# Semaphore waits in the retrieval stage's Vector engine loop, with a small marker write added after them

A Trainium2 kernel in raw Bass, reviewed for correctness before it was run.

## The reference

~~~python
import math
import jax, jax.numpy as jnp
from jax import lax
import numpy as np
D_MODEL = 1024
BATCH = 1
SEQ = 1024
DEPTH = 1
D_MIX = D_MODEL
ATTN_HEADS = 8
HEAD_DIM = 64
D_ATTN = ATTN_HEADS * HEAD_DIM
SGU_GROUPS = 4
SGU_CH = 128
D_SGU = SGU_GROUPS * SGU_CH
D_IN_PROJ = 3 * D_ATTN + 2 * D_SGU
CHUNK = 128
DILATED = ((128, 1), (512, 4), (2048, 16))
BLK = 128
NUM_BUCKETS = 32
MAX_DISTANCE = 2048
PEER_HEADS = 8
PEER_KEYS = 128
PEER_EXPERTS = PEER_KEYS * PEER_KEYS
PEER_D_KEY = 256
PEER_TOPK = 16
PEER_CHUNK = 128
EPS = 1e-6
NEG = -1e30
kernel_name = "hymba_sgu_dilated_attn_peer_layer"
def _rms(x, w):
    xf = x.astype(jnp.float32)
    y = xf * lax.rsqrt(jnp.mean(xf * xf, axis=-1, keepdims=True) + EPS)
    return (y * w.astype(jnp.float32)).astype(x.dtype)
def _t5_bucket(dist):
    max_exact = NUM_BUCKETS // 2
    d_f = jnp.maximum(dist, max_exact).astype(jnp.float32)
    large = max_exact + (jnp.log(d_f / max_exact) / math.log(MAX_DISTANCE / max_exact)
                         * (NUM_BUCKETS - max_exact)).astype(jnp.int32)
    large = jnp.minimum(large, NUM_BUCKETS - 1)
    return jnp.where(dist < max_exact, dist, large)
def _dilated_window_attention(q, k, v, rel_bias, window, dil):
    b, s, h, dh = q.shape
    w_sub = window // dil
    assert w_sub <= BLK
    L = s // dil
    nblk = -(-L // BLK)
    Lp = nblk * BLK
    def to_res(t):
        return t.reshape(b, L, dil, h, dh).transpose(0, 2, 1, 3, 4).reshape(b * dil, L, h, dh)
    qr, kr, vr = to_res(q), to_res(k), to_res(v)
    qb = jnp.pad(qr, ((0, 0), (0, Lp - L), (0, 0), (0, 0))).reshape(b * dil, nblk, BLK, h, dh)
    def kv_blocks(t):
        tp = jnp.pad(t, ((0, 0), (BLK, Lp - L), (0, 0), (0, 0))).reshape(b * dil, nblk + 1, BLK, h, dh)
        return jnp.concatenate([tp[:, :-1], tp[:, 1:]], axis=2)
    kb, vb = kv_blocks(kr), kv_blocks(vr)
    logits = jnp.einsum('bnqhd,bnkhd->bnhqk', qb, kb).astype(jnp.float32) * (HEAD_DIM ** -0.5)
    qi = jnp.arange(BLK)[:, None]
    kj = jnp.arange(2 * BLK)[None, :]
    rel = BLK + qi - kj
    bias = rel_bias[_t5_bucket(jnp.maximum(rel, 0) * dil)]
    logits = logits + bias.transpose(2, 0, 1).astype(jnp.float32)[None, None]
    kpos = jnp.arange(nblk)[:, None, None] * BLK - BLK + kj[None]
    valid = (rel >= 0)[None] & (rel <= w_sub)[None] & (kpos >= 0)
    logits = jnp.where(valid[None, :, None], logits, NEG)
    m = jnp.max(logits, axis=-1, keepdims=True)
    p = jnp.exp(logits - m)
    denom = jnp.sum(p, axis=-1, keepdims=True)
    o = jnp.einsum('bnhqk,bnkhd->bnqhd', p, vb.astype(jnp.float32)) / denom.transpose(0, 1, 3, 2, 4)
    lse = (m + jnp.log(denom))[..., 0].transpose(0, 1, 3, 2)
    o = o.reshape(b * dil, Lp, h, dh)[:, :L].reshape(b, dil, L, h, dh).transpose(0, 2, 1, 3, 4).reshape(b, s, h, dh)
    lse = lse.reshape(b * dil, Lp, h)[:, :L].reshape(b, dil, L, h).transpose(0, 2, 1, 3).reshape(b, s, h)
    return o, lse
def _spatial_gating(u, va, norm_w, w_s, b_s):
    b, s, _ = u.shape
    nc = s // CHUNK
    u = u.reshape(b, nc, CHUNK, SGU_GROUPS, SGU_CH)
    va = _rms(va.reshape(b, nc, CHUNK, SGU_GROUPS, SGU_CH), norm_w)
    w_masked = w_s * jnp.tril(jnp.ones((CHUNK, CHUNK), w_s.dtype))[None]
    spatial = jnp.einsum('gts,bnsgc->bntgc', w_masked, va) + b_s.T[None, None, :, :, None]
    return (u * spatial).reshape(b, s, D_SGU)
def _peer(xn, w_query, keys1, keys2, u_tab, v_tab):
    b, s, d = xn.shape
    t = b * s
    half = PEER_D_KEY // 2
    xf = xn.reshape(t, d)
    q = (xf @ w_query).reshape(t, PEER_HEADS, PEER_D_KEY)
    s1 = jnp.einsum('thd,hkd->thk', q[..., :half], keys1).astype(jnp.float32)
    s2 = jnp.einsum('thd,hkd->thk', q[..., half:], keys2).astype(jnp.float32)
    v1, i1 = lax.top_k(s1, PEER_TOPK)
    v2, i2 = lax.top_k(s2, PEER_TOPK)
    cand = (v1[..., :, None] + v2[..., None, :]).reshape(t, PEER_HEADS, PEER_TOPK * PEER_TOPK)
    cidx = (i1[..., :, None] * PEER_KEYS + i2[..., None, :]).reshape(t, PEER_HEADS, PEER_TOPK * PEER_TOPK)
    best, pos = lax.top_k(cand, PEER_TOPK)
    idx = jnp.take_along_axis(cidx, pos, axis=-1)
    gate = jax.nn.softmax(best, axis=-1)
    n_chunks = t // PEER_CHUNK
    n_sel = PEER_HEADS * PEER_TOPK
    def expert_block(args):
        xc, ic, gc = args
        u = jnp.take(u_tab, ic, axis=0)
        act = jax.nn.gelu(jnp.einsum('cd,ced->ce', xc, u).astype(jnp.float32))
        vv = jnp.take(v_tab, ic, axis=0)
        return jnp.einsum('ce,ced->cd', gc * act, vv.astype(jnp.float32)).astype(xc.dtype)
    y = lax.map(expert_block, (xf.reshape(n_chunks, PEER_CHUNK, d),
                               idx.reshape(n_chunks, PEER_CHUNK, n_sel),
                               gate.reshape(n_chunks, PEER_CHUNK, n_sel)))
    return y.reshape(b, s, d)
def setup_inputs(seed: int = 0) -> dict:
    key = jax.random.key(seed)
    ks = jax.random.split(key, 20)
    f32 = jnp.float32
    nrm = lambda k, shape, scale: jax.random.normal(k, shape, f32) * scale
    gain = lambda k, shape: 1.0 + 0.05 * jax.random.normal(k, shape, f32)
    return {
        "x": nrm(ks[0], (BATCH, SEQ, D_MODEL), 1.0),
        "ln1_w": gain(ks[1], (DEPTH, D_MODEL)),
        "w_in": nrm(ks[2], (DEPTH, D_MODEL, D_IN_PROJ), D_MODEL ** -0.5),
        "q_norm_w": gain(ks[3], (DEPTH, HEAD_DIM)),
        "k_norm_w": gain(ks[4], (DEPTH, HEAD_DIM)),
        "sgu_norm_w": gain(ks[5], (DEPTH, SGU_GROUPS, SGU_CH)),
        "sgu_w": nrm(ks[6], (DEPTH, SGU_GROUPS, CHUNK, CHUNK), CHUNK ** -0.5),
        "sgu_b": gain(ks[7], (DEPTH, SGU_GROUPS, CHUNK)),
        "mix_norm_w": gain(ks[8], (DEPTH, D_MIX)),
        "w_out": nrm(ks[9], (DEPTH, D_MIX, D_MODEL), D_MIX ** -0.5),
        "ln2_w": gain(ks[10], (DEPTH, D_MODEL)),
        "peer_w_query": nrm(ks[11], (DEPTH, D_MODEL, PEER_HEADS * PEER_D_KEY), D_MODEL ** -0.5),
        "peer_keys1": nrm(ks[12], (DEPTH, PEER_HEADS, PEER_KEYS, PEER_D_KEY // 2), (PEER_D_KEY // 2) ** -0.5),
        "peer_keys2": nrm(ks[13], (DEPTH, PEER_HEADS, PEER_KEYS, PEER_D_KEY // 2), (PEER_D_KEY // 2) ** -0.5),
        "peer_u": nrm(ks[14], (DEPTH, PEER_EXPERTS, D_MODEL), D_MODEL ** -0.5),
        "peer_v": nrm(ks[15], (DEPTH, PEER_EXPERTS, D_MODEL), D_MODEL ** -0.5),
        "rel_bias": nrm(ks[16], (NUM_BUCKETS, ATTN_HEADS), 0.1),
    }
def reference(x, ln1_w, w_in, q_norm_w, k_norm_w, sgu_norm_w, sgu_w, sgu_b, mix_norm_w, w_out,
              ln2_w, peer_w_query, peer_keys1, peer_keys2, peer_u, peer_v, rel_bias):
    b, s, _ = x.shape
    for l in range(DEPTH):
        h = _rms(x, ln1_w[l])
        proj = h @ w_in[l]
        q = proj[..., 0:D_ATTN].reshape(b, s, ATTN_HEADS, HEAD_DIM)
        k = proj[..., D_ATTN:2 * D_ATTN].reshape(b, s, ATTN_HEADS, HEAD_DIM)
        v = proj[..., 2 * D_ATTN:3 * D_ATTN].reshape(b, s, ATTN_HEADS, HEAD_DIM)
        ua = jax.nn.gelu(proj[..., 3 * D_ATTN:3 * D_ATTN + D_SGU])
        va = jax.nn.gelu(proj[..., 3 * D_ATTN + D_SGU:])
        q = _rms(q, q_norm_w[l])
        k = _rms(k, k_norm_w[l])
        outs, lses = [], []
        for window, dil in DILATED:
            o_p, lse_p = _dilated_window_attention(q, k, v, rel_bias, window, dil)
            outs.append(o_p)
            lses.append(lse_p)
        wts = jax.nn.softmax(jnp.stack(lses, axis=0), axis=0)
        attn = jnp.sum(wts[..., None] * jnp.stack(outs, axis=0), axis=0)
        attn = attn.astype(x.dtype).reshape(b, s, D_ATTN)
        sgu = _spatial_gating(ua, va, sgu_norm_w[l], sgu_w[l], sgu_b[l])
        mix = jnp.concatenate([_rms(attn, mix_norm_w[l, :D_ATTN]),
                               _rms(sgu, mix_norm_w[l, D_ATTN:])], axis=-1)
        x = x + mix @ w_out[l]
        hn = _rms(x, ln2_w[l])
        x = x + _peer(hn, peer_w_query[l], peer_keys1[l], peer_keys2[l], peer_u[l], peer_v[l])
    return x
_drawn_inputs = setup_inputs
def setup_inputs(seed=0):
    import zlib
    import numpy as np
    out = dict(_drawn_inputs(seed))
    spreads = {}
    factors = {'sgu_norm_w': 3.97,
     'sgu_b': 2.968,
     'ln2_w': 8.0,
     'peer_w_query': 5.271,
     'peer_keys1': 5.353,
     'peer_keys2': 5.377,
     'peer_u': 5.821,
     'peer_v': 5.243}
    for name, (base, spread) in spreads.items():
        noise = np.random.default_rng([zlib.crc32(name.encode()), seed]).standard_normal(out[name].shape)
        drawn = base * np.exp(spread * noise) if base else spread * noise
        out[name] = __import__('jax').numpy.asarray(drawn.astype(out[name].dtype))
    for name, factor in factors.items():
        out[name] = (out[name] * factor).astype(out[name].dtype)
    return out
~~~

## The kernel before

This version passed the check below.

Parts that the change does not touch are left out, as marked.

~~~python
from contextlib import ExitStack
import numpy as np
import concourse.bass as bass
from concourse import mybir
F32 = mybir.dt.float32
BF16 = mybir.dt.bfloat16
U32 = mybir.dt.uint32
ALU = mybir.AluOpType
ACT = mybir.ActivationFunctionType
AX_X = mybir.AxisListType.X
P = 128
SEQ = 1024
D = 1024
NT = SEQ // P
NK = D // P
HEADS = 8
DH = 64
DA = HEADS * DH
GROUPS = 4
D_IN = 5 * DA
NPROJ = D_IN // 512
EPS = 1e-6
NEG = -1e30
BUCKETS = 32
PH = 8
TOPK = 16
KEYS = 128
HALVES = 2 * PH
LOWEST = -3.0e38
BIAS_LEN = SEQ + P
GROUP = 4
NGROUP = KEYS // GROUP
TG = 32
BANK = 512
# ... lines 35 to 37 left out
def shape_constants():
# ... lines 39 to 43 left out
    bucket = np.where(d < exact, d, np.minimum(large, BUCKETS - 1))
    count = patterns(r)
    table = np.zeros((BUCKETS + 1, BIAS_LEN), np.float32)
    table[bucket, np.arange(BIAS_LEN)] = 1.0
    table[BUCKETS] = np.where(count > 0, np.log(np.maximum(count, 1)), NEG)
    ident = np.eye(P, dtype=np.float32)
    return {"bias_table": table, "ident": ident, "flip": np.ascontiguousarray(ident[::-1])}
class Steps:
    def __init__(self, engine, sem):
        self.engine, self.sem, self.count = engine, sem, 0
    def __call__(self, instruction):
        self.count += 1
        instruction.then_inc(self.sem, 1)
        return self.count
    def done(self, upto=None):
        self.engine.wait_ge(self.sem, self.count if upto is None else upto)
def input_projection(nc, dram, keep):
    with ExitStack() as ctx:
        sb = lambda name, shape, dt=F32: ctx.enter_context(nc.sbuf_tensor(name, shape, dt))
        sem = lambda name: ctx.enter_context(nc.semaphore(name))
# ... lines 64 to 68 left out
        acc = [ctx.enter_context(nc.psum_tensor(f"proj_acc{b}", [P, BANK], F32)) for b in range(8)]
# ... lines 70 to 134 left out
def attention_and_gating(nc, dram, keep):
    with ExitStack() as ctx:
        sb = lambda name, shape, dt=F32: ctx.enter_context(nc.sbuf_tensor(name, shape, dt))
        sem = lambda name: ctx.enter_context(nc.semaphore(name))
        psum = lambda name: ctx.enter_context(nc.psum_tensor(name, [P, BANK], F32))
# ... lines 140 to 157 left out
        s_ps = [ctx.enter_context(nc.psum_tensor(f"scores{b}", [P, 2 * BANK], F32)) for b in range(2)]
# ... lines 159 to 161 left out
        sgu_in = sem("sgu_loaded")
        dv, ac = sem("dve_steps"), sem("act_steps")
        inv_ready, std_ready, normed = sem("head_inv"), sem("head_rstd"), sem("qkv_normed")
        turned, turned_read = sem("qk_turned"), sem("qk_turned_read")
# ... lines 166 to 196 left out
        def _(dve):
            own = Steps(dve, dv)
            def norm(n, t, width, dim):
                runs = t.rearrange("p i (h d) -> p (i h) d", d=dim)
# ... lines 201 to 299 left out
            pe.wait_ge(turned_read, 16)
            pe.wait_ge(bias_in, 16)
            pe.wait_ge(row_read, 3)
            for n in range(16):
                if n >= 2:
                    pe.wait_ge(flipped_read, n - 1)
                pe.matmul(s_ps[n % 2][:, 0:BANK], flip[:], wide[:, n // 2, (n % 2) * 512:(n % 2 + 1) * 512],
                          start=True, stop=True).then_inc(flipped, 1)
            pe.wait_ge(flipped_read, 16)
            def scores(n):
                h, i = units[n]
                base, w = DH * (h % 2), (i + 1) * P
                if n >= 2:
                    pe.wait_ge(biased, n - 1)
                for c in range(0, w, BANK):
                    m = min(BANK, w - c)
                    last = pe.matmul(s_ps[n % 2][:, c:c + m], qT[base:base + DH, h // 2, i * P:(i + 1) * P],
                                     kT[base:base + DH, h // 2, c:c + m], start=True, stop=True)
                last.then_inc(scored, 1)
            turns = 0
            scores(0)
            for n, (h, i) in enumerate(units):
                if n + 1 < len(units):
                    scores(n + 1)
                pe.wait_ge(exped, n + 1)
                for c in range(0, i + 1, 4):
                    m = min(4, i + 1 - c)
                    if turns >= 2:
                        pe.wait_ge(pt_read, turns - 1)
                    for j in range(m):
                        last = pe.transpose(t_ps[turns % 2][:, j * P:(j + 1) * P], probs[:, n % 2, (c + j) * P:(c + j + 1) * P], ident[:])
                    last.then_inc(pt_ready, 1)
                    turns += 1
                pe.wait_ge(pt_read, turns)
                if n >= 2:
                    pe.wait_ge(pv_read, n - 1)
                for j in range(i + 1):
                    last = pe.matmul(o_ps[n % 2][:, 0:DH], probsT[:, n % 2, j * P:(j + 1) * P], v[:, j, h * DH:(h + 1) * DH],
                                     start=(j == 0), stop=(j == i))
                last.then_inc(pv_ready, 1)
            pe.wait_ge(masked, 1)
            for n in range(NT * GROUPS):
                i, g = n // GROUPS, n % GROUPS
                if n >= 2:
                    pe.wait_ge(gated, n - 1)
                pe.matmul(t_ps[n % 2][:, 0:P], sw[:, g], va[:, i, g * P:(g + 1) * P], start=True, stop=True).then_inc(mixed, 1)
def output_projection(nc, dram, keep):
    with ExitStack() as ctx:
        sb = lambda name, shape, dt=F32: ctx.enter_context(nc.sbuf_tensor(name, shape, dt))
        sem = lambda name: ctx.enter_context(nc.semaphore(name))
        x_sb, attn, gate, ident = keep["x"], keep["q"], keep["u"], keep["ident"]
        hnT = keep["hnT"]
        mixT = sb("mixT", [P, 2, NK, P])
        w = sb("w_out", [P, NK, D])
        junk = sb("square_junk2", [P, D])
        hn = sb("hn", [P, 2, D])
        mw, ln2 = sb("mix_norm_w", [P, NK]), sb("ln2", [P, NK])
        ssq, rstd = sb("mix_ssq", [P, 2 * NT]), sb("mix_rstd", [P, 2 * NT])
        ssq2, rstd2 = sb("ln2_ssq", [P, NT]), sb("ln2_rstd", [P, NT])
        turn_ps = [ctx.enter_context(nc.psum_tensor(f"mix_turn{b}", [P, BANK], F32)) for b in range(4)]
        out_ps = [ctx.enter_context(nc.psum_tensor(f"mix_out{b}", [P, BANK], F32)) for b in range(4)]
        w_in, small_in = sem("w_out_loaded"), sem("norms_loaded")
        dv = sem("dve_steps_o")
        ssq_ready, inv_ready, rstd_ready, scaled = sem("mix_ssq_ready"), sem("mix_inv_ready"), sem("mix_rstd_ready"), sem("mix_scaled")
        turned, turned_read, out_ready, added = sem("mix_turned"), sem("mix_turned_read"), sem("mix_product"), sem("x2_ready")
        ssq2_ready, inv2_ready, rstd2_ready = sem("x2_ssq_ready"), sem("x2_inv_ready"), sem("x2_rstd_ready")
        hn_ready, hn_turned, hn_read, hi_ready = sem("hn_ready"), sem("hn_turned"), sem("hn_turned_read"), sem("hn_hi_ready")
        block = ctx.enter_context(nc.Block())
        @block.sync
        def _(sp):
            sp.dma_start(mw[:], dram["mix_norm_w"]).then_inc(small_in, 16)
            sp.dma_start(ln2[:], dram["ln2"]).then_inc(small_in, 16)
            sp.dma_start(w[:], dram["w_out"].rearrange("(k p) n -> p k n", p=P)).then_inc(w_in, 16)
        @block.vector
        def _(dve):
            own = Steps(dve, dv)
            dve.wait_ge(small_in, 32)
            dve.wait_ge(ssq_ready, 2 * NT)
            own(dve.tensor_scalar(ssq[:], ssq[:], 1.0 / DA, EPS, ALU.mult, ALU.add))
            own.done()
            dve.reciprocal(ssq[:], ssq[:]).then_inc(inv_ready, 1)
            dve.wait_ge(rstd_ready, 1)
            def scale(i):
                dve.tensor_scalar(attn[:, i], attn[:, i], rstd[:, 2 * i:2 * i + 1], None, ALU.mult).then_inc(scaled, 1)
                dve.tensor_scalar(gate[:, i], gate[:, i], rstd[:, 2 * i + 1:2 * i + 2], None, ALU.mult).then_inc(scaled, 1)
            def mix_turned(i):
                if i >= 2:
                    dve.wait_ge(out_ready, 2 * (i - 1))
                for k in range(NK):
                    if k % 4 == 0:
                        dve.wait_ge(turned, 2 * i + k // 4 + 1)
                    last = dve.tensor_scalar(mixT[:, i % 2, k], turn_ps[2 * (i % 2) + k // 4][:, (k % 4) * P:(k % 4 + 1) * P],
                                             mw[:, k:k + 1], None, ALU.mult)
                    if k % 4 == 3:
                        last.then_inc(turned_read, 1)
            def residual(i):
                for c in range(2):
                    dve.wait_ge(out_ready, 2 * i + c + 1)
                    dve.tensor_tensor(x_sb[:, i, c * 512:(c + 1) * 512], x_sb[:, i, c * 512:(c + 1) * 512],
                                      out_ps[2 * (i % 2) + c][:], ALU.add).then_inc(added, 1)
            def inverse(i):
                dve.wait_ge(ssq2_ready, i + 1)
                own(dve.tensor_scalar(ssq2[:, i:i + 1], ssq2[:, i:i + 1], 1.0 / D, EPS, ALU.mult, ALU.add))
                own.done()
                dve.reciprocal(ssq2[:, i:i + 1], ssq2[:, i:i + 1]).then_inc(inv2_ready, 1)
                dve.wait_ge(rstd2_ready, i + 1)
                if i >= 2:
                    dve.wait_ge(hn_turned, 2 * (i - 1))
                dve.tensor_scalar(hn[:, i % 2], x_sb[:, i], rstd2[:, i:i + 1], None, ALU.mult).then_inc(hn_ready, 1)
            def hn_out(i):
                cols = slice(i * P, (i + 1) * P)
                for k in range(NK):
                    if k % 4 == 0:
                        dve.wait_ge(hn_turned, 2 * i + k // 4 + 1)
                    last = dve.tensor_scalar(hnT[:, k, cols], out_ps[2 * (i % 2) + k // 4][:, (k % 4) * P:(k % 4 + 1) * P],
                                             ln2[:, k:k + 1], None, ALU.mult)
                    if k % 4 == 3:
                        last.then_inc(hn_read, 1)
            for i in range(NT):
                scale(i)
            mix_turned(0)
            for i in range(NT):
                residual(i)
                if i + 1 < NT:
                    mix_turned(i + 1)
                inverse(i)
                hn_out(i)
        @block.scalar
        def _(act):
            for i in range(NT):
                for n, t in enumerate((attn, gate)):
                    if i or n:
                        act.wait_ge(ssq_ready, 2 * i + n)
                    act.activation(junk[:, 0:DA], t[:, i], ACT.Square, accum_out=ssq[:, 2 * i + n:2 * i + n + 1]).then_inc(ssq_ready, 1)
            act.wait_ge(inv_ready, 1)
            act.activation(rstd[:], ssq[:], ACT.Sqrt).then_inc(rstd_ready, 1)
            for i in range(NT):
                act.wait_ge(added, 2 * i + 2)
                act.wait_ge(ssq_ready, 2 * NT)
                if i:
                    act.wait_ge(ssq2_ready, i)
                act.activation(junk[:], x_sb[:, i], ACT.Square, accum_out=ssq2[:, i:i + 1]).then_inc(ssq2_ready, 1)
                act.wait_ge(inv2_ready, i + 1)
                act.activation(rstd2[:, i:i + 1], ssq2[:, i:i + 1], ACT.Sqrt).then_inc(rstd2_ready, 1)
        @block.tensor
        def _(pe):
            def turn_mix(i):
                pe.wait_ge(scaled, 2 * (i + 1))
                if i >= 2:
                    pe.wait_ge(turned_read, 2 * (i - 1))
                for k in range(NK):
                    src = attn if k < 4 else gate
                    last = pe.transpose(turn_ps[2 * (i % 2) + k // 4][:, (k % 4) * P:(k % 4 + 1) * P], src[:, i, (k % 4) * P:(k % 4 + 1) * P], ident[:])
                    if k % 4 == 3:
                        last.then_inc(turned, 1)
            def project(i):
                pe.wait_ge(turned_read, 2 * (i + 1))
                if i >= 2:
                    pe.wait_ge(hn_read, 2 * (i - 1))
                for c in range(2):
                    for k in range(NK):
                        last = pe.matmul(out_ps[2 * (i % 2) + c][:], mixT[:, i % 2, k], w[:, k, c * 512:(c + 1) * 512],
                                         start=(k == 0), stop=(k == NK - 1))
                    last.then_inc(out_ready, 1)
            def turn_hn(i):
                pe.wait_ge(hn_ready, i + 1)
                pe.wait_ge(added, 2 * (i + 1))
                for k in range(NK):
                    last = pe.transpose(out_ps[2 * (i % 2) + k // 4][:, (k % 4) * P:(k % 4 + 1) * P], hn[:, i % 2, k * P:(k + 1) * P], ident[:])
                    if k % 4 == 3:
                        last.then_inc(hn_turned, 1)
            turn_mix(0)
            pe.wait_ge(w_in, 16)
            for i in range(NT):
                project(i)
                if i + 1 < NT:
                    turn_mix(i + 1)
                turn_hn(i)
def retrieval(nc, dram, keep):
    with ExitStack() as ctx:
        sb = lambda name, shape, dt=F32: ctx.enter_context(nc.sbuf_tensor(name, shape, dt))
        sem = lambda name: ctx.enter_context(nc.semaphore(name))
        hnT, ident = keep["hnT"], keep["ident"]
        wq = sb("w_query", [P, NK, HALVES * P])
        keys = sb("keysT", [P, HALVES, KEYS])
        qT = sb("queryT", [P, HALVES, P])
        rest = sb("scores_left", [P, HALVES, KEYS])
        top = sb("top_values", [P, HALVES, TOPK])
        topi = sb("top_index", [P, HALVES, TOPK], U32)
        topf = sb("top_index_bf16", [P, HALVES, TOPK], BF16)
        cand = sb("candidates", [P, PH, TOPK * TOPK])
        cand2 = sb("candidates_left", [P, PH, TOPK * TOPK])
        best = sb("best", [P, PH, TOPK])
        pos = sb("best_pos", [P, PH, TOPK], U32)
        pa = [sb(f"pos_part{n}", [P, PH * TOPK], U32) for n in range(2)]
        pf = [sb(f"pos_part_f{n}", [P, PH * TOPK]) for n in range(2)]
        onehot = [sb(f"pos_onehot{n}", [P, PH * TOPK, TOPK], BF16) for n in range(2)]
        picks = sb("picks", [P, 3, PH * TOPK])
        esum = sb("gate_sum", [P, PH])
        iota16 = sb("iota16", [P, TOPK])
        q_ps = [ctx.enter_context(nc.psum_tensor(f"query{b}", [P, 4, P], F32)) for b in range(4)]
        s_ps = [ctx.enter_context(nc.psum_tensor(f"key_scores{b}", [P, 4, KEYS], F32)) for b in range(4)]
        loaded = sem("query_weights_loaded")
        dv = sem("dve_steps_r")
        iota_ready = sem("iota16_ready")
        q_ready, q_read, s_ready, s_read = sem("query_ready"), sem("query_read"), sem("key_scores_ready"), sem("key_scores_read")
        shifted, exped, picked, picks_turned, picks_read = (sem("best_shifted"), sem("gates_exped"), sem("picks_ready"),
                                                            sem("picks_turned"), sem("picks_turned_read"))
        block = ctx.enter_context(nc.Block())
        @block.sync
        def _(sp):
            sp.dma_start(keys[:], dram["keysT"]).then_inc(loaded, 16)
            sp.dma_start(wq[:], dram["w_query"].rearrange("(k p) n -> p k n", p=P)).then_inc(loaded, 16)
        @block.gpsimd
        def _(pool):
            pool.iota(iota16[:], [[1, TOPK]], base=0, channel_multiplier=0, allow_small_or_imprecise_dtypes=True).then_inc(iota_ready, 1)
        @block.tensor
        def _(pe):
            pe.wait_ge(loaded, 32)
            with pe.Fori(0, NT) as i:
                for b in range(4):
                    for n in range(4):
                        for k in range(NK):
                            last = pe.matmul(q_ps[b][:, n], wq[:, k, (4 * b + n) * P:(4 * b + n + 1) * P], hnT[:, k, bass.ts(i, P)],
                                             start=(k == 0), stop=(k == NK - 1))
                    last.then_inc(q_ready, 1)
                for b in range(4):
                    pe.wait_ge(q_read, 4 * i + b + 1)
                    for n in range(4):
                        last = pe.matmul(s_ps[b][:, n], qT[:, 4 * b + n], keys[:, 4 * b + n], start=True, stop=True)
                    last.then_inc(s_ready, 1)
                pe.wait_ge(picked, i + 1)
                for n in range(3):
                    last = pe.transpose(q_ps[0][:, n], picks[:, n], ident[:])
                last.then_inc(picks_turned, 1)
                pe.wait_ge(picks_read, i + 1)
        @block.scalar
        def _(act):
            with act.Fori(0, NT) as i:
                for b in range(4):
                    act.wait_ge(q_ready, 4 * i + b + 1)
                    act.activation(qT[:, 4 * b:4 * b + 4], q_ps[b][:], ACT.Copy).then_inc(q_read, 1)
                act.wait_ge(shifted, i + 1)
                act.activation(picks[:, 2].rearrange("p (h k) -> p h k", k=TOPK), best[:], ACT.Exp).then_inc(exped, 1)
        @block.vector
        def _(dve):
            dve.wait_ge(iota_ready, 1)
            with dve.Fori(0, NT) as i:
                count = [0]
                def own(instruction):
                    count[0] += 1
                    instruction.then_inc(dv, 1)
                def done():
                    dve.wait_ge(dv, i * STEPS_PER_TILE + count[0])
                for hh in range(HALVES):
                    if hh % 4 == 0:
                        dve.wait_ge(s_ready, 4 * i + hh // 4 + 1)
                    own(dve.max(top[:, hh, 0:8], s_ps[hh // 4][:, hh % 4]))
                done()
                for hh in range(HALVES):
                    own(dve.max_index(topi[:, hh, 0:8], top[:, hh, 0:8], s_ps[hh // 4][:, hh % 4]))
                    dve.match_replace(rest[:, hh], top[:, hh, 0:8], s_ps[hh // 4][:, hh % 4], LOWEST).then_inc(s_read, 1)
                dve.wait_ge(s_read, 16 * i + 16)
                for hh in range(HALVES):
                    own(dve.max(top[:, hh, 8:16], rest[:, hh]))
                done()
                for hh in range(HALVES):
                    own(dve.max_index(topi[:, hh, 8:16], top[:, hh, 8:16], rest[:, hh]))
                halves = top[:].rearrange("p (h s) k -> p h s k", s=2)
                own(dve.tensor_tensor(cand[:].rearrange("p h (a b) -> p h a b", b=TOPK),
                                      halves[:, :, 0].unsqueeze(3).broadcast_to([P, PH, TOPK, TOPK]),
                                      halves[:, :, 1].unsqueeze(2).broadcast_to([P, PH, TOPK, TOPK]), ALU.add))
                done()
                own(dve.tensor_copy(topf[:], topi[:]))
                for h in range(PH):
                    own(dve.max(best[:, h, 0:8], cand[:, h]))
                done()
                for h in range(PH):
                    own(dve.max_index(pos[:, h, 0:8], best[:, h, 0:8], cand[:, h]))
                    own(dve.match_replace(cand2[:, h], best[:, h, 0:8], cand[:, h], LOWEST))
                done()
                for h in range(PH):
                    own(dve.max(best[:, h, 8:16], cand2[:, h]))
                done()
                for h in range(PH):
                    own(dve.max_index(pos[:, h, 8:16], best[:, h, 8:16], cand2[:, h]))
                done()
                own(dve.tensor_copy(esum[:], best[:, :, 0]))
                own(dve.tensor_single_scalar(pa[0][:], pos[:].rearrange("p h k -> p (h k)"), 4, ALU.logical_shift_right))
                own(dve.tensor_single_scalar(pa[1][:], pos[:].rearrange("p h k -> p (h k)"), 15, ALU.bitwise_and))
                done()
                dve.tensor_tensor(best[:], best[:], esum[:].unsqueeze(2).broadcast_to([P, PH, TOPK]), ALU.subtract).then_inc(shifted, 1)
                for n in range(2):
                    own(dve.tensor_copy(pf[n][:], pa[n][:]))
                done()
                for n in range(2):
                    own(dve.tensor_tensor(onehot[n][:], pf[n][:].unsqueeze(2).broadcast_to([P, PH * TOPK, TOPK]),
                                          iota16[:].unsqueeze(1).broadcast_to([P, PH * TOPK, TOPK]), ALU.is_equal))
                done()
                pairs = topf[:].rearrange("p (h s) k -> p h s k", s=2)
                for n in range(2):
                    four = onehot[n][:].rearrange("p (h j) k -> p h j k", j=TOPK)
                    own(dve.tensor_tensor(four, four, pairs[:, :, n].unsqueeze(2).broadcast_to([P, PH, TOPK, TOPK]), ALU.mult))
                dve.wait_ge(exped, i + 1)
                gates = picks[:, 2].rearrange("p (h k) -> p h k", k=TOPK)
                own(dve.tensor_reduce(esum[:], gates, AX_X, ALU.add))
                done()
                own(dve.reciprocal(esum[:], esum[:]))
                for n in range(2):
                    own(dve.tensor_reduce(picks[:, n], onehot[n][:], AX_X, ALU.add))
                done()
                dve.tensor_tensor(gates, gates, esum[:].unsqueeze(2).broadcast_to([P, PH, TOPK]), ALU.mult).then_inc(picked, 1)
                dve.wait_ge(picks_turned, i + 1)
                own(dve.tensor_copy(keep["i1T"][:, bass.ts(i, P)], q_ps[0][:, 0]))
                own(dve.tensor_copy(keep["i2T"][:, bass.ts(i, P)], q_ps[0][:, 1]))
                own(dve.tensor_copy(keep["gate_hi"][:, bass.ts(i, P)], q_ps[0][:, 2]))
                done()
                dve.tensor_tensor(keep["gate_lo"][:, bass.ts(i, P)], q_ps[0][:, 2], keep["gate_hi"][:, bass.ts(i, P)], ALU.subtract).then_inc(picks_read, 1)
                assert count[0] == STEPS_PER_TILE, count
STEPS_PER_TILE = 122
def gate_matrices(nc, dram, keep):
    with ExitStack() as ctx:
        sb = lambda name, shape, dt=F32: ctx.enter_context(nc.sbuf_tensor(name, shape, dt))
        sem = lambda name: ctx.enter_context(nc.semaphore(name))
        iota = sb("iota", [P, KEYS, TG], BF16)
        hnT, hn_split, tile_copy = keep["hnT"], keep["hn_split"], sb("tile_copy", [P, SEQ])
        split_steps = sem("split_steps")
        a = sb("onehot_i1", [P, 2, KEYS, TG], BF16)
        b = sb("onehot_i2", [P, KEYS, TG], BF16)
        bh, bl = sb("gated_hi", [P, 2, KEYS, TG], BF16), sb("gated_lo", [P, 2, KEYS, TG], BF16)
        stage = sb("gate_stage", [P, 2, KEYS, TG])
        g_ps = [ctx.enter_context(nc.psum_tensor(f"gates{n}", [P, 4, KEYS], F32)) for n in range(8)]
        iota_ready, b_ready, onehots = sem("iota_ready"), sem("onehot_i2_ready"), sem("onehots_ready")
        gates_ready, gates_read = sem("gates_ready"), sem("gates_read")
        stored = [sem("gates_stored0"), sem("gates_stored1")]
        block = ctx.enter_context(nc.Block())
        per = TG // 4
        gates_dram = dram["gates"]
        def over_groups(engine, body):
            body(0, 0, True)
            body(1, 1, True)
            with engine.Fori(1, SEQ // TG // 2) as pair:
                body(pair * 2, 0, False)
                body(pair * 2 + 1, 1, False)
        @block.gpsimd
        def _(pool):
            pool.iota(iota[:], [[1, KEYS], [0, TG]], base=0, channel_multiplier=0, allow_small_or_imprecise_dtypes=True).then_inc(iota_ready, 1)
            for k in range(NK):
                pool.tensor_copy(tile_copy[:], hnT[:, k]).then_inc(split_steps, 1)
                pool.wait_ge(split_steps, 3 * k + 1)
                pool.tensor_copy(hn_split[:, k, 0], tile_copy[:]).then_inc(split_steps, 1)
                pool.wait_ge(split_steps, 3 * k + 2)
                pool.tensor_tensor(hn_split[:, k, 1], tile_copy[:], hn_split[:, k, 0], ALU.subtract).then_inc(split_steps, 1)
                pool.wait_ge(split_steps, 3 * k + 3)
        @block.vector
        def _(dve):
            dve.wait_ge(iota_ready, 1)
            def build(m, s, fresh):
                tokens = lambda name: keep[name][:, bass.ts(m, TG)].unsqueeze(1).broadcast_to([P, KEYS, TG])
                dve.tensor_tensor(b[:], iota[:], tokens("i2T"), ALU.is_equal).then_inc(b_ready, 1)
                if not fresh:
                    dve.wait_ge(gates_ready, per * (m - 1))
                dve.tensor_tensor(a[:, s], iota[:], tokens("i1T"), ALU.is_equal).then_inc(onehots, 1)
                dve.wait_ge(b_ready, m + 1)
                dve.tensor_tensor(bh[:, s], b[:], tokens("gate_hi"), ALU.mult).then_inc(onehots, 1)
                dve.tensor_tensor(bl[:, s], b[:], tokens("gate_lo"), ALU.mult).then_inc(onehots, 1)
                dve.wait_ge(onehots, 3 * m + 3)
            over_groups(dve, build)
        @block.tensor
        def _(pe):
            def multiply(m, s, fresh):
                pe.wait_ge(onehots, 3 * m + 3)
                for n in range(per):
                    if not fresh or s:
                        pe.wait_ge(gates_read, per * (m - 1) + n + 1)
                    for t in range(4):
                        at = 4 * n + t
                        pe.matmul(g_ps[n][:, t], a[:, s, :, at], bh[:, s, :, at], start=True, stop=False)
                        last = pe.matmul(g_ps[n][:, t], a[:, s, :, at], bl[:, s, :, at], start=False, stop=True)
                    last.then_inc(gates_ready, 1)
            over_groups(pe, multiply)
        @block.scalar
        def _(act):
            def evacuate(m, s, fresh):
                if not fresh:
                    act.wait_ge(stored[s], (m - s) * 8)
                for n in range(per):
                    act.wait_ge(gates_ready, per * m + n + 1)
                    act.activation(stage[:, s, :, 4 * n:4 * n + 4].rearrange("p i t -> p t i"), g_ps[n][:], ACT.Copy).then_inc(gates_read, 1)
            over_groups(act, evacuate)
        @block.sync
        def _(sp):
            def store(m, s, fresh):
                sp.wait_ge(gates_read, per * (m + 1))
                sp.dma_start(gates_dram[:, :, bass.ds(m, 1)].rearrange("p g o i t -> p g (o i t)"),
                             stage[:, s].rearrange("p (g i) t -> p g (i t)", i=GROUP)).then_inc(stored[s], 16)
            over_groups(sp, store)
            for s in range(2):
                sp.wait_ge(stored[s], 16 * SEQ // TG // 2)
def experts(nc, dram, keep):
    with ExitStack() as ctx:
        sb = lambda name, shape, dt=F32: ctx.enter_context(nc.sbuf_tensor(name, shape, dt))
        sem = lambda name: ctx.enter_context(nc.semaphore(name))
        hn_hi, hn_lo, y = keep["hn_split"][:, :, 0], keep["hn_split"][:, :, 1], keep["x"]
        u_raw, v_raw = sb("u_raw", [P, 2, NK, P]), sb("v_raw", [P, 2, D])
        u_hi, u_lo = sb("u_hi", [P, 2, NK, P], BF16), sb("u_lo", [P, 2, NK, P], BF16)
        v_hi, v_lo = sb("v_hi", [P, 2, GROUP, D], BF16), sb("v_lo", [P, 2, GROUP, D], BF16)
        gates = sb("gates", [P, 2, SEQ // TG, GROUP, TG])
        act_sb = sb("gelu", [P, 2, SEQ])
        h_hi, h_lo = sb("h_hi", [P, 2, GROUP, SEQ], BF16), sb("h_lo", [P, 2, GROUP, SEQ], BF16)
        a_ps = [ctx.enter_context(nc.psum_tensor(f"act{b}", [P, SEQ], F32)) for b in range(2)]
        y_ps = [ctx.enter_context(nc.psum_tensor(f"y{b}", [P, BANK], F32)) for b in range(4)]
        u_loaded, v_loaded, g_loaded = ([sem(f"{n}_loaded{s}") for s in range(2)] for n in ("u", "v", "gates"))
        u_hi_ready, u_split, v_hi_ready, v_split = sem("u_hi_ready"), sem("u_split"), sem("v_hi_ready"), sem("v_split")
        u_mult, gelu_ready, h_gated, h_hi_ready, h_product = sem("u_multiplied"), sem("gelu_ready"), sem("h_gated"), sem("h_hi_ready"), sem("h_product")
        y_ready, y_added, out_done = sem("y_ready"), sem("y_added"), sem("out_stored")
        block = ctx.enter_context(nc.Block())
        u_dram, v_dram, g_dram = dram["peer_u"], dram["peer_v"], dram["gates"]
        LAST = NGROUP - 1
        def over_groups(engine, body):
            body(0, 0)
            body(1, 1)
            with engine.Fori(1, NGROUP // 2 - 1) as pair:
                body(pair * 2, 0)
                body(pair * 2 + 1, 1)
            body(NGROUP - 2, 0)
            body(LAST, 1)
        def first(g):
            return isinstance(g, int) and g == 0
        @block.sync
        def _(sp):
            def load_u(n, s):
                sp.dma_start(u_raw[:, s], u_dram[bass.ds(n, 1)].rearrange("o p k e -> (o p) k e")).then_inc(u_loaded[s], 16)
            def load_v(n, s):
                sp.dma_start(v_raw[:, s], v_dram[:, bass.ds(n, 1)].rearrange("p o d -> p (o d)")).then_inc(v_loaded[s], 16)
            def load_g(g, s):
                sp.dma_start(gates[:, s].rearrange("p g i t -> p (g i t)"),
                             g_dram[:, bass.ds(g, 1)].rearrange("p o g i t -> p (o g i t)")).then_inc(g_loaded[s], 16)
            for n in range(2):
                load_u(n, n)
                load_v(n, n)
            load_g(0, 0)
            def group(g, s):
                if not (isinstance(g, int) and g == LAST):
                    if not first(g):
                        sp.wait_ge(h_gated, 2 * GROUP * g)
                    load_g(g + 1, 1 - s)
                for c in range(GROUP):
                    n = g * GROUP + c
                    if isinstance(g, int) and n + 2 >= KEYS:
                        continue
                    sp.wait_ge(u_split, n + 1)
                    load_u(n + 2, c % 2)
                    sp.wait_ge(v_split, n + 1)
                    load_v(n + 2, c % 2)
            over_groups(sp, group)
            for i in range(NT):
                sp.wait_ge(y_added, 16 * LAST + 2 * i + 2)
                sp.dma_start(dram["out"][i * P:(i + 1) * P], y[:, i]).then_inc(out_done, 16)
            sp.wait_ge(out_done, 16 * NT)
        @block.scalar
        def _(act):
            def split_u(n, c):
# ... lines 763 to 857 left out
def build(nc, dram):
    with ExitStack() as ctx:
        sb = lambda name, shape, dt=F32: ctx.enter_context(nc.sbuf_tensor(name, shape, dt))
# ... lines 861 to 867 left out
        with ExitStack() as mixed:
            for name in ("q", "u"):
                keep[name] = mixed.enter_context(nc.sbuf_tensor(name, [P, NT, DA], F32))
            with ExitStack() as inner:
                for name in ("k", "v", "va"):
                    keep[name] = inner.enter_context(nc.sbuf_tensor(name, [P, NT, DA], F32))
# ... lines 874 to 885 left out
def dump(nc, dram, tensors):
    with nc.semaphore("dumped") as s, nc.Block() as block:
# ... lines 888 to 909 left out
def kernel(**inputs):
# ... lines 911 to 914 left out
    dram = {k: nc.dram_tensor(f"in_{k}", v.shape, F32, kind="ExternalInput").ap() for k, v in arrays.items()}
    dram["bias_scratch"] = nc.dram_tensor("bias_scratch", (HEADS, BIAS_LEN), F32, kind="Internal").ap()
    dram["gates"] = nc.dram_tensor("gates_scratch", (P, NGROUP, SEQ // TG, GROUP, TG), F32, kind="Internal").ap()
    dram["out"] = nc.dram_tensor("out", (SEQ, D), F32, kind="ExternalOutput").ap()
# ... lines 919 to 922 left out
~~~

## The change

In the retrieval loop the Vector engine's top-k instructions came directly behind semaphore waits. The change adds a helper that waits and then clears a one-column scratch tile, `wait_mark`, so that a simple `memset` takes the place directly after the wait and the top-k instruction follows it. All the `done()` waits, the waits on `s_ready` and the wait on `s_read` go through the helper. Semaphore targets, step counts and results are meant to stay as they were.

~~~diff
--- before.py
+++ after.py
@@ -496,8 +496,9 @@
         onehot = [sb(f"pos_onehot{n}", [P, PH * TOPK, TOPK], BF16) for n in range(2)]
         picks = sb("picks", [P, 3, PH * TOPK])
         esum = sb("gate_sum", [P, PH])
         iota16 = sb("iota16", [P, TOPK])
+        wait_mark = sb("wait_mark", [P, 1])
         q_ps = [ctx.enter_context(nc.psum_tensor(f"query{b}", [P, 4, P], F32)) for b in range(4)]
         s_ps = [ctx.enter_context(nc.psum_tensor(f"key_scores{b}", [P, 4, KEYS], F32)) for b in range(4)]
         loaded = sem("query_weights_loaded")
         dv = sem("dve_steps_r")
@@ -548,19 +549,22 @@
                 count = [0]
                 def own(instruction):
                     count[0] += 1
                     instruction.then_inc(dv, 1)
+                def wait_before_max(semaphore, value):
+                    dve.wait_ge(semaphore, value)
+                    dve.memset(wait_mark[:], 0.0)
                 def done():
-                    dve.wait_ge(dv, i * STEPS_PER_TILE + count[0])
+                    wait_before_max(dv, i * STEPS_PER_TILE + count[0])
                 for hh in range(HALVES):
                     if hh % 4 == 0:
-                        dve.wait_ge(s_ready, 4 * i + hh // 4 + 1)
+                        wait_before_max(s_ready, 4 * i + hh // 4 + 1)
                     own(dve.max(top[:, hh, 0:8], s_ps[hh // 4][:, hh % 4]))
                 done()
                 for hh in range(HALVES):
                     own(dve.max_index(topi[:, hh, 0:8], top[:, hh, 0:8], s_ps[hh // 4][:, hh % 4]))
                     dve.match_replace(rest[:, hh], top[:, hh, 0:8], s_ps[hh // 4][:, hh % 4], LOWEST).then_inc(s_read, 1)
-                dve.wait_ge(s_read, 16 * i + 16)
+                wait_before_max(s_read, 16 * i + 16)
                 for hh in range(HALVES):
                     own(dve.max(top[:, hh, 8:16], rest[:, hh]))
                 done()
                 for hh in range(HALVES):
~~~

## The check

The check is the build for the chip, then a run in the instruction-level simulator with its race detector on. The run must end, and the outputs must be finite and agree with the reference within bounds. The ways it can end:

A. it passes
B. a data race: two accesses to the same memory (SBUF, PSUM or DRAM) that nothing orders, a PSUM bank conflict among them
C. a semaphore race: a wait that different increments can meet, or an increment or clear that is not ordered with a wait and can change what the wait sees
D. deadlock or hang: instructions wait on each other for ever, whether the build finds the cycle, the simulator stops, or the run times out
E. NaN or inf turns up in an output or on the way
F. wrong values: finite, but they differ from the reference by more than the check allows
G. a read of memory that was never written or still holds another tile's data, or an access out of bounds
H. the build refuses the kernel: no space, an operand or instruction that the hardware rules do not allow, or a check of the builder such as low-precision accumulation
I. the chip stops the program with an error

## The review, before the run

**What is new.** The change adds one buffer, `wait_mark` `[P, 1]`, and one unsignalled instruction, `dve.memset(wait_mark[:], 0.0)`. Only the Vector engine writes the tile and nothing reads it. No stale or uninitialised read is possible, and no value can change. The only hazard the change can add is write against write on this tile.

**How the kernel treats one engine's own accesses.** The kernel does not rely on program order for elementwise engines.
- In `output_projection`, ScalarE writes `junk` repeatedly and nothing reads it. Still, `act.wait_ge(ssq_ready, 2 * i + n)` stands before each rewrite, and later `act.wait_ge(ssq2_ready, i)`. Each of those squares has its own `ssq` column, so reuse of `junk` is the visible reason to wait.
- In `gate_matrices`, `dve.wait_ge(onehots, 3 * m + 3)` closes each group before `b` is rewritten.
- In the other direction, `mix_turned` signals only every fourth `tensor_scalar`. A wait on a later Vector instruction therefore covers the earlier ones.

So two memsets are ordered if, between them, the engine waits for something issued after the first.

**Memset pairs, one trip.**
- The memset at `hh = 12` is followed by four signalled `max` instructions. The next `done()` waits for `count[0] = 16`, so this pair is ordered.
- The memset of that `done()` is followed by 16 `match_replace` instructions that increment `s_read`. The wait for `16 * i + 16` covers it.
- Each later `done()` waits for `own` instructions issued after the previous memset, so these are ordered.
- Across trips, the last memset precedes the `gate_lo` subtraction, which increments `picks_read`. PE waits for that before its next trip, and its `s_ready` follows. This is ordered.
- The memsets at `hh = 0, 4, 8, 12` are different. Each follows only `wait_before_max(s_ready, 4 * i + hh // 4 + 1)`. `s_ready` comes from PE after `pe.wait_ge(q_read, 4 * i + b + 1)`, and `q_read` comes from ScalarE after `q_ready`. Nothing in that chain depends on a Vector instruction of this trip. The four `max` instructions in between increment `dv`, but no wait on `dv` comes before `hh = 12` is past.

That leaves three consecutive pairs per trip writing the same 4 bytes per partition with only issue order between them. Before the change this loop was safe, because each `max` wrote its own `top[:, hh, 0:8]`. The equal value 0.0 keeps the numbers right, but a detector that works by address and ordering does not look at values.

**Least trusted place.** The `wait_before_max` call inside the first `for hh in range(HALVES)` loop. The open question is whether the detector lets in-order Vector writes to one address pass. The waits around `junk` suggest it does not.

**Checked and found safe.**
- Counts: memset does not go through `own`, so `STEPS_PER_TILE = 122` and `i * STEPS_PER_TILE + count[0]` hold. `s_read` still gets 16 per trip and `s_ready` 4.
- Deadlock: every wait keeps its semaphore and target, and memset waits on nothing more.
- Space: retrieval's tiles come to about 119 KiB per partition. With `x`, `hnT` and the small kept tiles the total is about 192 KiB if `hn_split` is allocated later. That is below the roughly 208 KiB usable that the Trainium skill's SBUF page gives, so 4 more bytes fit.
- PSUM: memset targets SBUF, and the reads of `s_ps` still come behind their waits.
- Operands: an fp32 memset on 128 partitions from partition 0 is ordinary.
- Numerics: no data path changes.

**Chances.** A 0.21, B 0.73, C 0.01, D 0.01, E 0.005, F 0.01, G 0.005, H 0.015, I 0.005.

Forecast: B.

## The result

The version failed with a data race.

~~~text
RaceCondition: Single-core race (core 0)
WRITE(wait_mark) without proper synchronization with prior op WRITE(wait_mark) which is DVE instruction #616, but this WRITE is only synchronized with DVE instructions through #615.
Prior Instruction I-4033 : DVE Memset wait:S[key_scores_ready]>=R[DVE_tmp_4030] out=[dt.float32@wait_mark_set:[[1, 128], [1, 1]]] mode=Const constant=0 
Current Instruction I-4041 : DVE Memset wait:S[key_scores_ready]>=R[DVE_tmp_4038] out=[dt.float32@wait_mark_set:[[1, 128], [1, 1]]] mode=Const constant=0 
~~~

## The repair

A later version passed the same check. Against the failing version:

~~~diff
--- before.py
+++ after.py
@@ -491,19 +491,19 @@
         cand2 = sb("candidates_left", [P, PH, TOPK * TOPK])
         best = sb("best", [P, PH, TOPK])
         pos = sb("best_pos", [P, PH, TOPK], U32)
         pa = [sb(f"pos_part{n}", [P, PH * TOPK], U32) for n in range(2)]
         pf = [sb(f"pos_part_f{n}", [P, PH * TOPK]) for n in range(2)]
         onehot = [sb(f"pos_onehot{n}", [P, PH * TOPK, TOPK], BF16) for n in range(2)]
         picks = sb("picks", [P, 3, PH * TOPK])
         esum = sb("gate_sum", [P, PH])
         iota16 = sb("iota16", [P, TOPK])
-        wait_mark = sb("wait_mark", [P, 1])
+        wait_mark = sb("wait_mark", [P, 32])
         q_ps = [ctx.enter_context(nc.psum_tensor(f"query{b}", [P, 4, P], F32)) for b in range(4)]
         s_ps = [ctx.enter_context(nc.psum_tensor(f"key_scores{b}", [P, 4, KEYS], F32)) for b in range(4)]
         loaded = sem("query_weights_loaded")
         dv = sem("dve_steps_r")
         iota_ready = sem("iota16_ready")
         q_ready, q_read, s_ready, s_read = sem("query_ready"), sem("query_read"), sem("key_scores_ready"), sem("key_scores_read")
         shifted, exped, picked, picks_turned, picks_read = (sem("best_shifted"), sem("gates_exped"), sem("picks_ready"),
                                                             sem("picks_turned"), sem("picks_turned_read"))
         block = ctx.enter_context(nc.Block())
@@ -540,25 +540,26 @@
                 for b in range(4):
                     act.wait_ge(q_ready, 4 * i + b + 1)
                     act.activation(qT[:, 4 * b:4 * b + 4], q_ps[b][:], ACT.Copy).then_inc(q_read, 1)
                 act.wait_ge(shifted, i + 1)
                 act.activation(picks[:, 2].rearrange("p (h k) -> p h k", k=TOPK), best[:], ACT.Exp).then_inc(exped, 1)
         @block.vector
         def _(dve):
             dve.wait_ge(iota_ready, 1)
             with dve.Fori(0, NT) as i:
-                count = [0]
+                count, marks = [0], [0]
                 def own(instruction):
                     count[0] += 1
                     instruction.then_inc(dv, 1)
                 def wait_before_max(semaphore, value):
                     dve.wait_ge(semaphore, value)
-                    dve.memset(wait_mark[:], 0.0)
+                    dve.memset(wait_mark[:, marks[0]:marks[0] + 1], 0.0)
+                    marks[0] += 1
                 def done():
                     wait_before_max(dv, i * STEPS_PER_TILE + count[0])
                 for hh in range(HALVES):
                     if hh % 4 == 0:
                         wait_before_max(s_ready, 4 * i + hh // 4 + 1)
                     own(dve.max(top[:, hh, 0:8], s_ps[hh // 4][:, hh % 4]))
                 done()
                 for hh in range(HALVES):
                     own(dve.max_index(topi[:, hh, 0:8], top[:, hh, 0:8], s_ps[hh // 4][:, hh % 4]))
~~~

## Which parts matter

Each of these was run through the same check:

- only the part of the repair at lines 500 to 500 (from `wait_mark = sb("wait_mark", [P, 1])`) of the failing version: failed with a data race, as before
- only the part of the repair at lines 549 to 549 (from `count = [0]`) of the failing version: failed with a data race, as before
- the repair without its part at lines 500 to 500 (from `wait_mark = sb("wait_mark", [P, 1])`) of the failing version: was refused by the build ("IndexError: slice (Some(1), Some(2), None) for dimension 1 is out of range [0, 1] for [128, 1] /   line 886, in build: retrieval(nc, dram, keep) /   line 545, in retrieval: @block.vector")
- the repair without its part at lines 555 to 555 (from `dve.memset(wait_mark[:], 0.0)`) of the failing version: failed with a data race, as before

## Why

**The fault.** The helper writes one fixed place on every call: `dve.memset(wait_mark[:], 0.0)`. In the first loop it runs at `hh` = 0, 4, 8 and 12, each time behind `wait_before_max(s_ready, 4 * i + hh // 4 + 1)`. `s_ready` is the semaphore named `key_scores_ready`.

`s_ready` is raised by PE. Before raising it, PE waits on `pe.wait_ge(q_read, 4 * i + b + 1)`, and `q_read` comes from ScalarE behind `q_ready`. No step of that chain needs a Vector instruction of the same trip. The memset signals nothing. The four `max` instructions after it increment `dv`, but the first wait on `dv` is the `done()` after the loop. So two neighbouring memsets of this group write the same 4 bytes per partition with only issue order between them.

**The message.** Both instructions named are memsets of `wait_mark` that wait on `key_scores_ready`, so both come from this loop. The later one is synchronized through Vector instruction #615, and the earlier one is #616, just past that bound.

That fits the pair `hh` = 0 and `hh` = 4. Were the earlier memset the one at `hh` = 4, the instruction just before it would be a `max` of the first four, and no wait has yet covered those. This is an inference from the code and the two numbers.

**The repair.** Each call in a trip gets its own column: `dve.memset(wait_mark[:, marks[0]:marks[0] + 1], 0.0)`, then `marks[0] += 1`. A trip makes 4 calls on `s_ready`, 1 on `s_read` and 13 through `done()`, which is 18 columns out of 32.

A column is written again only in the next trip. By then the `gate_lo` subtraction has incremented `picks_read`, PE has waited for it with `pe.wait_ge(picks_read, i + 1)`, and the next `s_ready` follows that. So the repair cures the conflict: within a trip no two memsets share bytes, and across trips they are ordered. It does not just hide the check.

**What the part runs decide.**
- The wider tile alone still raced, since `wait_mark[:]` still covers the same bytes on each call.
- The counter at line 549 alone still raced, since nothing used it.
- With the rest of the repair but the old memset line, the race stayed.
- Without the wider tile the build refused the slice from 1 to 2, which is the second call.

The column index in the memset removes the race; the wider tile makes it legal. The counter's initial value is needed because the new lines use `marks`; the repair without it was not run. A width of 18 would be enough by the count above (not run).

**Not settled.** The tool reports one pair only. Whether it would also have raised the pairs at 4 and 8, and at 8 and 12, was not run, though by the code they stand alike. The loop trip is not shown. Giving the memset its own increment and waiting on it before the next one should also order the writes (not run).

## On a chip

By the code, no harm to the result follows: both writes store 0.0 to the same bytes and nothing reads `wait_mark`, so whichever lands last leaves the same content. The check objects to the missing order, whatever the values; no chip run is shown.

## The review in hindsight

The forecast was right, and it named the place the tool then named. The deciding step was to treat the new tile as a buffer with a writer to be ordered, although nothing reads it, and to walk back from `s_ready` through `q_read` and `q_ready`: "Nothing in that chain depends on a Vector instruction of this trip."

It also separated the ordered pairs from the unordered ones. The memsets before `done()` waits are covered by later counted instructions, and those across trips by `picks_read`. The repaired version reuses its columns from trip to trip and passes, which agrees with the second claim.

The one question it left open, whether the detector accepts in-order Vector writes to one address, it answered from the waits around `junk`. The message confirms that answer. It counted three unordered pairs per trip; the run shows one, and the other two rest on the code alone.

## What to carry to other kernels

When a change adds a scratch write, even one that nothing reads and that always stores the same value, find for each pair of writes the wait that covers the earlier one. A wait on another engine's semaphore orders two instructions of one engine only if that semaphore's increment depends on the first of them or on something the engine did after it. A helper that is called at every wait puts the same write in many places, so check each call site by itself. Giving each call its own bytes removes the conflict within a trip; then check reuse across trips.
